# A change to a kernel

A Trainium2 kernel in Tile. Each change is traced through the code before it is run; then its result is given, and at the end why.

## The inputs

From the reference program:

~~~python
D_MODEL = 1024
BATCH = 1
SEQ = 1024
DEPTH = 1
HEAD_DIM = 64
SB_HEADS = D_MODEL // (2 * HEAD_DIM)
SWA_HEADS = D_MODEL // (2 * HEAD_DIM)
SWA_KV_HEADS = max(1, SWA_HEADS // 4)
SB_WIDTH = SB_HEADS * HEAD_DIM
SWA_WIDTH = SWA_HEADS * HEAD_DIM
SWA_KV_WIDTH = SWA_KV_HEADS * HEAD_DIM
MIX_WIDTH = SB_WIDTH + SWA_WIDTH
IN_COLS = 3 * SB_WIDTH + SWA_WIDTH + 2 * SWA_KV_WIDTH
BLOCK = 128
WINDOW = 128
REL_BUCKETS = 32
REL_MAX_DIST = 128
D_FF = -((-8 * D_MODEL) // (3 * 256)) * 256
ALPHA = (2 * DEPTH) ** 0.25
BETA_INIT = (8 * DEPTH) ** -0.25
LN_EPS = 1e-5
RMS_EPS = 1e-6
kernel_name = "stickbreak_swa_sink_hybrid_deepnorm"
_first_inputs = setup_inputs
_narrow_inputs = setup_inputs
_drawn_inputs = setup_inputs
def setup_inputs(seed: int = 0) -> dict:
    key = jax.random.key(seed)
    ks = jax.random.split(key, 16)
    f32 = jnp.float32
    n = lambda k, shape, s: jax.random.normal(k, shape, f32) * s
    return {
        "x": n(ks[0], (BATCH, SEQ, D_MODEL), 1.0),
        "ln_in_g": 1.0 + n(ks[1], (D_MODEL,), 0.02),
        "ln_in_b": n(ks[2], (D_MODEL,), 0.02),
        "w_in": n(ks[3], (DEPTH, D_MODEL, IN_COLS), D_MODEL ** -0.5),
        "sb_norm_g": 1.0 + n(ks[4], (DEPTH, SB_WIDTH), 0.02),
        "swa_norm_g": 1.0 + n(ks[5], (DEPTH, SWA_WIDTH), 0.02),
        "sinks": n(ks[6], (DEPTH, SWA_HEADS), 0.5),
        "rel_bias": n(ks[7], (REL_BUCKETS, SWA_HEADS), 0.5),
        "w_out": n(ks[8], (DEPTH, MIX_WIDTH, D_MODEL), MIX_WIDTH ** -0.5 * BETA_INIT),
        "ln1_g": 1.0 + n(ks[9], (DEPTH, D_MODEL), 0.02),
        "ln1_b": n(ks[10], (DEPTH, D_MODEL), 0.02),
        "w_gate_up": n(ks[11], (DEPTH, D_MODEL, 2 * D_FF), D_MODEL ** -0.5),
        "w_down": n(ks[12], (DEPTH, D_FF, D_MODEL), D_FF ** -0.5 * BETA_INIT),
        "ln2_g": 1.0 + n(ks[13], (DEPTH, D_MODEL), 0.02),
        "ln2_b": n(ks[14], (DEPTH, D_MODEL), 0.02),
    }
def setup_inputs(seed=0):
    import zlib
    import numpy as np
    out = dict(_first_inputs(seed))
    spreads = {}
    factors = {'sb_norm_g': 8.0,
     'swa_norm_g': 8.0,
     'sinks': 8.0,
     'ln1_g': 2.74,
     'ln1_b': 2.806,
     'ln2_g': 2.749,
     'ln2_b': 2.873}
    for name, (base, spread) in spreads.items():
        noise = np.random.default_rng([zlib.crc32(name.encode()), seed]).standard_normal(out[name].shape)
        drawn = base * np.exp(spread * noise) if base else spread * noise
        out[name] = __import__('jax').numpy.asarray(drawn.astype(out[name].dtype))
    for name, factor in factors.items():
        out[name] = (out[name] * factor).astype(out[name].dtype)
    return out
def setup_inputs(seed=0):
    out = dict(_narrow_inputs(seed))
    wider = {'sb_norm_g': 3.88, 'swa_norm_g': 3.75, 'ln2_g': 3.09, 'ln2_b': 3.09}
    for name, times in wider.items():
        mean = out[name].mean()
        out[name] = (mean + times * (out[name] - mean)).astype(out[name].dtype)
    return out
def setup_inputs(seed=0):
    import zlib
    import numpy as np
    out = dict(_drawn_inputs(seed))
    spreads = {}
    factors = {}
    for name, (base, spread) in spreads.items():
        noise = np.random.default_rng([zlib.crc32(name.encode()), seed]).standard_normal(out[name].shape)
        drawn = base * np.exp(spread * noise) if base else spread * noise
        out[name] = __import__('jax').numpy.asarray(drawn.astype(out[name].dtype))
    for name, factor in factors.items():
        out[name] = (out[name] * factor).astype(out[name].dtype)
    return out
~~~

## The kernel

This version passes the check below.

~~~python
import math
from contextlib import ExitStack
import numpy as np
import concourse.bacc as _bacc
import concourse.bass as bass
import concourse.tile as tile
from concourse import mybir
from concourse._compat import with_exitstack
from concourse.bass_utils import run_bass_kernel_spmd as _run
from concourse.masks import make_identity
F32 = mybir.dt.float32
F32R = mybir.dt.float32r
AF = mybir.ActivationFunctionType
ALU = mybir.AluOpType
AX = mybir.AxisListType
PSUM = bass.MemoryType.PSUM
DRAM = bass.MemoryType.DRAM
P = 128
S = 1024
D = 1024
KT = D // P
NT = S // P
HD = 64
NPAIR = 4
WINDOW = 128
BUCKETS = 32
MAX_DIST = 128
D_FF = 2816
NF = D_FF // P
KF = NF // 2
ALPHA = 2.0 ** 0.25
LN_EPS = 1e-5
RMS_EPS = 1e-6
SCALE = HD ** -0.5
BIG = -(2.0 ** 100)
SB = 4
AB = 5
ZB = 2
HPO = 60
def _f(ap):
    return ap.bitcast(F32)
@with_exitstack
def layer(ctx: ExitStack, tc: tile.TileContext, x, ln_in, w_sw, w_sb, norm_g,
          sinks, rel_bias, onehot, w_out, ln1, w_gu, w_down, ln2, out):
    nc = tc.nc
    pe, act, dve, pool, sp = nc.tensor, nc.scalar, nc.vector, nc.gpsimd, nc.sync
    cst = ctx.enter_context(tc.tile_pool(name="cst", bufs=1))
    dram = ctx.enter_context(tc.tile_pool(name="dram", bufs=1, space=DRAM))
    st = ctx.enter_context(tc.tile_pool(name="st", bufs=4))
    padl = ctx.enter_context(tc.tile_pool(name="padl", bufs=1)).tile([P, 56], F32, name="padl")
    padr = ctx.enter_context(tc.tile_pool(name="padr", bufs=1, side="right")).tile([P, 56], F32, name="padr")
    dve.memset(padl, 0.0)
    dve.memset(padr, 0.0)
    ident = cst.tile([P, P], F32, name="ident")
    make_identity(nc, ident)
    mhalf = cst.tile([P, 1], F32, name="mhalf")
    dve.memset(mhalf, -0.5)
    ones = cst.tile([P, 1], F32, name="ones")
    dve.memset(ones, 1.0)
    h_dram = [dram.tile([P, D], F32, name=f"h_dram{t}") for t in range(NT)]
    o_dram = [dram.tile([P, S], F32, name=f"o_dram{k}") for k in range(KT)]
    acc_dram = [dram.tile([P, D], F32, name=f"acc_dram{t}") for t in range(NT)]
    h1_dram = [dram.tile([P, D], F32, name=f"h1_dram{t}") for t in range(NT)]
    a_dram = [dram.tile([P, 7, 512], F32, name=f"a_dram{k}") for k in range(KF)]
    e_dram = dram.tile([8, 384], F32, name="e_dram")
    def split_w(raw, hi, lo):
        act.copy(hi, raw)
        pool.tensor_tensor(out=lo, in0=raw, in1=_f(hi), op=ALU.subtract)
    def split_ps(ps, hi, lo):
        act.copy(hi, ps)
        dve.tensor_tensor(out=lo, in0=ps, in1=_f(hi), op=ALU.subtract)
    def rpow(dst, var, scale, eps):
        dve.tensor_scalar(out=var, in0=var, scalar1=scale, scalar2=eps, op0=ALU.mult, op1=ALU.add)
        pool.tensor_tensor(out=dst, in0=var, in1=mhalf, op=ALU.pow)
    def ln_stats(xt, n=2):
        bst = st.tile([P, n, 6], F32, tag=f"bst{n}", name="bst")
        w = D // n
        for i in range(n):
            dve.bn_stats(out=bst[:, i, :], in_=xt[:, i * w:(i + 1) * w])
        mv = st.tile([P, 2], F32, tag="mv", name="mv")
        dve.bn_aggr(out=mv, in_=bst)
        rstd = st.tile([P, 1], F32, tag="rstd", name="rstd")
        rpow(rstd, mv[:, 1:2], 1.0, LN_EPS)
        return mv[:, 0:1], rstd
    def ln_apply(dst, xt, g, b, fast=False):
        mu, rstd = ln_stats(xt)
        if fast:
            dve.scalar_tensor_tensor(out=dst, in0=xt, scalar=mu, in1=g, op0=ALU.subtract, op1=ALU.mult)
            for i in range(2):
                h = slice(i * 512, i * 512 + 512)
                dve.scalar_tensor_tensor(out=dst[:, h], in0=dst[:, h], scalar=rstd, in1=b[:, h],
                                         op0=ALU.mult, op1=ALU.add)
            return
        nmu = st.tile([P, 1], F32, tag="nmu", name="nmu")
        dve.tensor_scalar(out=nmu, in0=mu, scalar1=-1.0, scalar2=None, op0=ALU.mult)
        for i in range(2):
            h = slice(i * 512, i * 512 + 512)
            act.activation(dst[:, h], xt[:, h], AF.Identity, bias=nmu)
            dve.scalar_tensor_tensor(out=dst[:, h], in0=dst[:, h], scalar=rstd, in1=g[:, h],
                                     op0=ALU.mult, op1=ALU.mult)
            pool.tensor_tensor(out=dst[:, h], in0=dst[:, h], in1=b[:, h], op=ALU.add)
    def bc_load(dst, src):
        sp.dma_start(dst, src.unsqueeze(0).broadcast_to([P, D]))
    def mm3(ps, ops):
        n = len(ops) * 3
        i = 0
        for sh, sl, mh, ml in ops:
            for a, b in ((sh, mh), (sh, ml), (sl, mh)):
                pe.matmul(ps, a, b, start=(i == 0), stop=(i == n - 1))
                i += 1
    r_stack = ExitStack()
    rp = r_stack.enter_context(tc.tile_pool(name="rp", bufs=4, side="right", reuse_waits="tile"))
    c1p = r_stack.enter_context(tc.tile_pool(name="c1p", bufs=4, side="right", reuse_waits="tile"))
    xh, xl = [], []
    for c in range(4):
        xh.append((c1p, rp)[c // 2].tile([P, KT, 256], F32R, tag="r", name=f"xh{c}"))
        xl.append((c1p, rp)[c // 2].tile([P, KT, 256], F32R, tag="r", name=f"xl{c}"))
    l_stack = ExitStack()
    ws = l_stack.enter_context(tc.tile_pool(name="ws", bufs=3, reuse_waits="tile"))
    def w_raw(src, shape=(P, KT, P)):
        raw = ws.tile(list(shape), F32, tag="raw", bufs=2, name="raw")
        sp.dma_start(raw, src)
        return raw
    def w_tiles(shape=(P, KT, P)):
        return (ws.tile(list(shape), F32R, tag="whi", name="whi"),
                ws.tile(list(shape), F32R, tag="wlo", name="wlo"))
    strips = [w_sw[s] for s in (4, 5, 0, 1, 2, 3)] + [w_sb[w * 4 + p] for p in range(NPAIR) for w in range(3)]
    loaded = []
    def strip(i, ahead=2):
        while len(loaded) < min(len(strips), i + ahead):
            i_ = len(loaded)
            raw = w_raw(strips[i_])
            hi, lo = (U([P, KT, P], "whu"), U([P, KT, P], "wlu")) if i_ == 3 else w_tiles()
            split_w(raw, hi, lo)
            loaded.append((hi, lo))
        return loaded[i]
    def ahead(gen):
        while True:
            with tc.high_priority(offset=HPO):
                v = next(gen, None)
            if v is None:
                return
            yield v
    def merge(a, ta, b, tb):
        a = ahead(a)
        ca = cb = 0.0
        while a is not None or b is not None:
            if b is None or (a is not None and ca / ta <= cb / tb):
                v = next(a, None)
                if v is None:
                    a = None
                else:
                    ca += v
            else:
                v = next(b, None)
                if v is None:
                    b = None
                else:
                    cb += v
    ub_stack = ExitStack()
    ub = ub_stack.enter_context(tc.tile_pool(name="ub", bufs=17, reuse_waits="tile"))
    bb_stack = ExitStack()
    bb = bb_stack.enter_context(tc.tile_pool(name="bb", bufs=2, side="right", reuse_waits="tile"))
    bps = ctx.enter_context(tc.tile_pool(name="bps", bufs=2, space=PSUM, reuse_waits="tile"))
    def U(shape, name, dt=F32R):
        return ub.tile(shape, dt, tag="u", name=name)
    def attile(shape, name, dt=F32R):
        return bb.tile(shape, dt, tag="at", bufs=AB, name=name)
    xts = {}
    def load_x(t):
        xts[t] = (attile if t < 5 else U)([P, D], f"x{t}", F32)
        for h in ((slice(0, 512), slice(512, D)) if t == 0 else (slice(0, D),)):
            sp.dma_start(xts[t][:, h], x[t * P:(t + 1) * P, h])
    row = U([1, D], "row", F32)
    sp.dma_start(row, ln_in[1].unsqueeze(0))
    load_x(0)
    g_in = U([P, D], "g_in", F32)
    b_in = U([P, D], "b_in", F32)
    bc_load(g_in, ln_in[0])
    load_x(1)
    row1 = cst.tile([1, P], F32, name="row1")
    dve.memset(row1, 1.0)
    for h in (slice(0, 512), slice(512, D)):
        ps = bps.tile([P, 512], F32, tag="pp", name="bc")
        pe.matmul(ps, row1, row[:, h], start=True, stop=True)
        act.copy(b_in[:, h], ps)
    sink = cst.tile([P, 8], F32, name="sink")
    nsink = cst.tile([P, 8], F32, name="nsink")
    sp.dma_start(sink, sinks.unsqueeze(0).broadcast_to([P, 8]))
    pool.tensor_scalar(out=nsink, in0=sink, scalar1=-1.0, scalar2=None, op0=ALU.mult)
    brk = bb.tile([P, 512], F32, tag="brk", bufs=1, name="brk")
    zero = cst.tile([P, 1], F32, name="zero")
    dve.memset(zero, 0.0)
    gT = cst.tile([P, KT], F32, name="gT")
    def build_bias():
        sp.dma_start(gT, norm_g)
        rb = cst.tile([BUCKETS + 1, 8], F32, name="rb")
        dve.memset(rb, BIG)
        sp.dma_start(rb[0:BUCKETS], rel_bias)
        oh = bb.tile([BUCKETS + 1, 384], F32, tag="s1", bufs=SB, name="oh")
        sp.dma_start(oh, onehot)
        pe_ = bps.tile([8, 384], F32, tag="av", name="pe_")
        pe.matmul(pe_, rb, oh, start=True, stop=True)
        es = bb.tile([8, 384], F32, tag="s1", bufs=SB, name="es")
        act.copy(es, pe_)
        act.dma_start(e_dram, es)
        dve.memset(brk, 0.0)
        pool.affine_select(out=brk[:, 512 - P:], in_=brk[:, 512 - P:], pattern=[[-1, P]], base=0,
                           channel_multiplier=1, compare_op=ALU.is_gt, fill=1.0)
    def load_bias(g):
        b = U([P, 4, 256], "bias", F32)
        sp.dma_start(b, bass.AP(tensor=e_dram.tensor, offset=e_dram.offset + 4 * g * 384,
                                ap=[[1, P], [384, 4], [1, 256]]))
        return b
    def entry(t):
        xt = xts.pop(t)
        ln_apply(xt, xt, g_in, b_in, t < 3)
        c, o = t // 2, (t % 2) * P
        for g in range(2):
            ps = bps.tile([P, 4, P], F32, tag="tr", name="trx")
            for i in range(4):
                k = 4 * g + i
                pe.transpose(ps[:, i, :], xt[:, k * P:(k + 1) * P], ident)
            split_ps(ps, xh[c][:, 4 * g:4 * g + 4, o:o + P], xl[c][:, 4 * g:4 * g + 4, o:o + P])
        act.mul(xt, xt, ALPHA)
        act.dma_start(h_dram[t], xt)
    def xmul(w, c0, nc_):
        hi, lo = w
        ps = bps.tile([P, nc_, 256], F32, tag="pp", name="pp")
        for h in range(nc_):
            mm3(ps[:, h, :], [(hi[:, k, :], lo[:, k, :], xh[c0 + h][:, k, :], xl[c0 + h][:, k, :])
                              for k in range(KT)])
        return ps.rearrange("p a b -> p (a b)"), slice(c0 * 256, (c0 + nc_) * 256)
    def put_k(ps, tok, kd, kl):
        for e in range(2):
            a, b = slice(e * 64, e * 64 + 64), slice(64 - e * 64, 128 - e * 64)
            act.copy(kd[e][a, tok], ps[a])
            act.copy(kd[e][b, tok], ps[a])
            dve.tensor_tensor(out=kl[e][a, tok], in0=ps[a], in1=_f(kd[e][a, tok]), op=ALU.subtract)
            sp.dma_start(_f(kl[e][b, tok]), _f(kl[e][a, tok]))
    def put_q(ps, tok, q, e, hi_row):
        r = slice(e * 64, e * 64 + 64)
        h, l = slice(hi_row, hi_row + 64), slice(64 - hi_row, 128 - hi_row)
        act.copy(q[h, tok], ps[r])
        dve.tensor_tensor(out=q[l, tok], in0=ps[r], in1=_f(q[h, tok]), op=ALU.subtract)
    def put_v(ps, c0, nc_, vts):
        n = 2 * nc_
        vr = ws.tile([P, n, P], F32, tag="raw", bufs=2, name="vr")
        dve.tensor_copy(vr.rearrange("p a b -> p (a b)"), ps)
        pv = bps.tile([P, n, 2, 64], F32, tag="pp", name="pv")
        for i in range(n):
            pe.transpose(pv[:, i], vr[:, i, :], ident)
        for e in range(2):
            split_ps(pv[:, :, e, :], vts[e][:, 2 * c0:2 * c0 + n, 0, :], vts[e][:, 2 * c0:2 * c0 + n, 1, :])
    def swa_q(g, i, q, c0, nc_):
        ps, tok = xmul(strip(2 + 2 * g + i), c0, nc_)
        for e in range(2):
            put_q(ps, tok, q[2 * i + e], e, 64 * g)
    def swa_project(g, q):
        for i in range(2):
            for c in range(2):
                swa_q(g, i, q, 2 * c, 2)
                yield 1.0
    def swa_attend(g, q, kd, kl, vts, bias):
        for n in range(NT):
            tok = slice(n * P, (n + 1) * P)
            nk = P if n == 0 else 2 * P
            kb = nk // P
            keys = slice((n + 1) * P - nk, (n + 1) * P)
            Ls = []
            nm = st.tile([P, 4], F32, tag="nm", name="nm")
            for i in range(2):
                ps = bps.tile([P, 2, nk], F32, tag="z", bufs=ZB, name="lg")
                for e in range(2):
                    j = 2 * i + e
                    pe.matmul(ps[:, e, :], q[j][:, tok], kd[g][:, keys], start=True, stop=False)
                    pe.matmul(ps[:, e, :], q[j][:, tok], kl[g][:, keys], start=False, stop=True)
                L = bb.tile([P, 2, nk], F32, tag=("s1", "s2")[i], bufs=SB, name="L")
                dve.scalar_tensor_tensor(out=L, in0=ps, scalar=SCALE,
                                         in1=bias[:, 2 * i:2 * i + 2, 0:nk][:, :, ::-1],
                                         op0=ALU.mult, op1=ALU.add)
                dve.tensor_reduce(out=nm[:, 2 * i:2 * i + 2], in_=L, axis=AX.X, op=ALU.max, negate=True)
                Ls.append(L)
            hs = slice(4 * g, 4 * g + 4)
            dve.tensor_tensor(out=nm, in0=nm, in1=nsink[:, hs], op=ALU.min)
            es = st.tile([P, 4], F32, tag="es", name="es")
            dve.tensor_tensor(out=es, in0=sink[:, hs], in1=nm, op=ALU.add)
            den = st.tile([P, 4], F32, tag="den", name="den")
            for j in range(4):
                act.activation(Ls[j // 2][:, j % 2, :], Ls[j // 2][:, j % 2, :], AF.Exp, bias=nm[:, j:j + 1],
                               accum_out=den[:, j:j + 1])
            act.activation(es, es, AF.Exp)
            dve.tensor_tensor(out=den, in0=den, in1=es, op=ALU.add)
            rd = st.tile([P, 4], F32, tag="rd", name="rd")
            dve.reciprocal(rd, den)
            for i in range(2):
                pool.tensor_tensor(out=Ls[i], in0=Ls[i],
                                   in1=rd[:, 2 * i:2 * i + 2].unsqueeze(2).broadcast_to([P, 2, nk]), op=ALU.mult)
            av = bps.tile([P, 4, P], F32, tag="av", name="av")
            for b in range(kb):
                at = attile([P, 2, 4, P], "at")
                ah, al = at[:, 0], at[:, 1]
                ps = bps.tile([P, 4, P], F32, tag="tr", name="trp")
                for j in range(4):
                    pe.transpose(ps[:, j, :], Ls[j // 2][:, j % 2, b * P:(b + 1) * P], ident)
                split_ps(ps, ah, al)
                v = vts[g][:, n - kb + 1 + b].rearrange("p a d -> p (a d)")
                pe.matmul(av, v, ah, start=(b == 0), stop=False)
                pe.matmul(av, v, al, start=False, stop=(b == kb - 1))
            oT = bb.tile([P, 2, P], F32, tag="oT", name="oT")
            for e in range(2):
                r = slice(e * 64, e * 64 + 64)
                act.copy(oT[r], av[64:128, e::2, :])
                dve.tensor_tensor(out=oT[r], in0=av[0:64, e::2, :], in1=oT[r], op=ALU.add)
            for i in range(2):
                act.dma_start(o_dram[4 + 2 * g + i][:, tok], oT[:, i, :])
            yield 1.0
    def sb_project(p, qs, kd, kl, vts):
        for w in range(3):
            for c in range(2):
                ps, tok = xmul(strip(6 + 3 * p + w), 2 * c, 2)
                if w == 0:
                    for e in range(2):
                        put_q(ps, tok, qs[e], e, 64 * e)
                elif w == 1:
                    put_k(ps, tok, kd, kl)
                else:
                    put_v(ps, 2 * c, 2, vts)
                yield 1.0
    def sb_unit(qs, kd, kl, e, qb, t0, t1, carry):
        w = (t1 - t0) * P
        keys = slice(t0 * P, t1 * P)
        tok = slice(qb * P, (qb + 1) * P)
        s1 = bb.tile([P, w], F32, tag="s1", bufs=SB, name="s1")
        s2 = bb.tile([P, w + 1], F32, tag="s2", bufs=SB, name="s2")
        ps = bps.tile([P, w], F32, tag="z", bufs=ZB, name="z")
        pe.matmul(ps, qs[:, tok], kd[:, keys], start=True, stop=False)
        pe.matmul(ps, qs[:, tok], kl[:, keys], start=False, stop=True)
        act.activation(s2[:, 0:w], ps, AF.Sigmoid, scale=-SCALE)
        act.activation(s1, ps, AF.Sigmoid, scale=SCALE)
        last = t1 - 1 == qb
        if last:
            pool.affine_select(out=s1[:, w - P:], in_=s1[:, w - P:], pattern=[[-1, P]], base=0,
                               channel_multiplier=1, compare_op=ALU.is_gt, fill=0.0)
        else:
            pool.tensor_copy(s2[:, w:w + 1], carry)
        dve.tensor_tensor_scan(s2[:, 0:w][:, ::-1], s2[:, 0:w][:, ::-1],
                               brk[:, 512 - w:][:, ::-1] if last else zero.broadcast_to([P, w]),
                               1.0 if last else carry, ALU.mult, ALU.max)
        m = w - 1 if last else w
        pool.tensor_tensor(out=s1[:, 0:m], in0=s1[:, 0:m], in1=s2[:, 1:m + 1], op=ALU.mult)
        if t0 > 0:
            carry = st.tile([P, 1], F32, tag="carry", bufs=6, name="carry")
            pool.tensor_copy(carry, s2[:, 0:1])
        return s1, carry
    def sb_attend(p, qs, kd, kl, vts):
        for c in range(4):
            oT = bb.tile([P, 256], F32, tag="oT", name="oT")
            for e in range(2):
                nb = 2 * c + 2
                av = bps.tile([P, 2, P], F32, tag="av", name="av")
                carry = [None, None]
                for t0, t1 in ([(0, nb)] if nb <= 4 else [(4, nb), (0, 4)]):
                    ats = [attile([P, 2, 2, 2, P], "at") for u in range(t0, t1, 2)]
                    for i in range(2):
                        qb = 2 * c + i
                        te = min(t1, qb + 1)
                        A, carry[i] = sb_unit(qs[e], kd[e], kl[e], e, qb, t0, te, carry[i])
                        m = te - t0
                        ps = bps.tile([P, m, P], F32, tag="tr", name="tra")
                        for j in range(m):
                            pe.transpose(ps[:, j, :], A[:, j * P:(j + 1) * P], ident)
                        for w in range(0, m, 2):
                            at, e_ = ats[w // 2], min(m, w + 2)
                            split_ps(ps[:, w:e_], at[:, 0, 0:e_ - w, i, :], at[:, 1, 0:e_ - w, i, :])
                        if i == 0:
                            yield float(m)
                    for t in range(t0, t1):
                        at = ats[(t - t0) // 2]
                        i0 = 1 if t == nb - 1 else 0
                        vt = vts[e][:, t].rearrange("p a d -> p (a d)")
                        first, fin = (t == (4 if nb > 4 else 0)), t == (3 if nb > 4 else nb - 1)
                        pe.matmul(av[:, i0:, :], vt, at[:, 0, t % 2, i0:, :], start=first, stop=False)
                        pe.matmul(av[:, i0:, :], vt, at[:, 1, t % 2, i0:, :], start=False, stop=fin)
                    if t0 == 0:
                        af = av.rearrange("p a b -> p (a b)")
                        r = slice(e * 64, e * 64 + 64)
                        act.copy(oT[r], af[64:128])
                        dve.tensor_tensor(out=oT[r], in0=af[0:64], in1=oT[r], op=ALU.add)
                        if e == 1:
                            act.dma_start(o_dram[p][:, c * 256:(c + 1) * 256], oT)
                    yield float(m)
    def wo_fill(k, hi, lo):
        raw = w_raw(w_out[k * P:(k + 1) * P, :], (P, D))
        act.activation(hi, raw, AF.Copy, scale=gT[:, k:k + 1])
        dve.scalar_tensor_tensor(out=lo, in0=raw, scalar=gT[:, k:k + 1], in1=_f(hi),
                                 op0=ALU.mult, op1=ALU.subtract)
    def out_load(g, c):
        m = U([P, 4, 256], "m", F32)
        for i in range(4):
            sp.dma_start(m[:, i, :], o_dram[4 * g + i][:, c * 256:(c + 1) * 256])
        mh, ml = w_tiles((P, 4, 256))
        split_w(m, mh, ml)
        act.activation(m, m, AF.Square)
        pool.tensor_tensor(out=m[:, 0:2], in0=m[:, 0:2], in1=m[:, 2:4], op=ALU.add)
        pool.tensor_tensor(out=m[:, 0], in0=m[:, 0], in1=m[:, 1], op=ALU.add)
        return mh, ml, m[:, 0]
    def out_proj(c, m, wo, acc):
        mh, ml, ss = m
        for i in range(2):
            t = 2 * c + i
            tok = slice(i * P, (i + 1) * P)
            pr = bps.tile([P, 1], F32, tag="pp", name="pr")
            pe.matmul(pr, ss[:, tok], ones, start=True, stop=True)
            var = st.tile([P, 1], F32, tag="var", name="var")
            dve.tensor_scalar(out=var, in0=pr, scalar1=1.0 / 512, scalar2=RMS_EPS, op0=ALU.mult, op1=ALU.add)
            r = st.tile([P, 1], F32, tag="r", name="r")
            pool.tensor_tensor(out=r, in0=var, in1=mhalf, op=ALU.pow)
            for d in range(2):
                ds = slice(d * 512, d * 512 + 512)
                ps = bps.tile([P, 512], F32, tag="pp", name="pc")
                mm3(ps, [(mh[:, k, tok], ml[:, k, tok], wo[k][0][:, ds], wo[k][1][:, ds]) for k in range(4)])
                dve.scalar_tensor_tensor(out=acc[i][:, ds], in0=ps, scalar=r, in1=acc[i][:, ds],
                                         op0=ALU.mult, op1=ALU.add)
            yield t, acc[i]
    def units():
        bias0 = load_bias(0)
        q0 = [U([P, S], "q") for _ in range(4)]
        kd = [U([P, S], "kd") for _ in range(2)]
        kl = [U([P, S], "kl") for _ in range(2)]
        vts = [U([P, NT, 2, 64], "v") for _ in range(2)]
        return bias0, q0, kd, kl, vts
    strip(0, 2)
    load_x(2)
    load_x(3)
    strip(2, 2)
    for t in range(4, NT):
        load_x(t)
    build_bias()
    bias0, q0, kd, kl, vts = units()
    att0 = swa_attend(0, q0, kd, kl, vts, bias0)
    entry(0)
    entry(1)
    for c in range(4):
        ps, tok = xmul(strip(0), c, 1)
        put_k(ps, tok, kd, kl)
        ps, tok = xmul(strip(1), c, 1)
        put_v(ps, c, 1, vts)
        if c < 3:
            entry(2 * c + 2)
            entry(2 * c + 3)
        swa_q(0, 0, q0, c, 1)
        swa_q(0, 1, q0, c, 1)
        if c > 0:
            next(att0)
            next(att0)
    bias1 = load_bias(1)
    q1 = [U([P, S], "q") for _ in range(4)]
    merge(att0, 2, swa_project(1, q1), 4)
    def sb_tiles():
        return ([U([P, S], "q") for _ in range(2)], [U([P, S], "kd") for _ in range(2)],
                [U([P, S], "kl") for _ in range(2)],
                [U([P, NT, 2, 64], "v") for _ in range(2)])
    cur = sb_tiles()
    merge(swa_attend(1, q1, kd, kl, vts, bias1), 8, sb_project(0, *cur), 6)
    for p in range(NPAIR - 1):
        nxt = sb_tiles()
        merge(sb_attend(p, *cur), 72, sb_project(p + 1, *nxt), 6)
        cur = nxt
    wo = []
    for k in range(4):
        w = c1p.tile([P, 2, D], F32R, tag="r", name=f"wo{k}")
        wo.append((w[:, 0], w[:, 1]))
    for k in range(4):
        wo_fill(4 + k, *wo[k])
    def load_acc(c, src):
        res = []
        for t in (2 * c, 2 * c + 1):
            res.append(U([P, D], "res", F32))
            sp.dma_start(res[-1], src[t])
        return res
    def c1_steps():
        ms = [out_load(1, 0), out_load(1, 1)]
        for c in range(4):
            for t, r in out_proj(c, ms[c], wo, load_acc(c, h_dram)):
                sp.dma_start(acc_dram[t], r)
                yield 1.0
            if c < 2:
                ms.append(out_load(1, c + 2))
    merge(sb_attend(NPAIR - 1, *cur), 72, c1_steps(), 8)
    bb_stack.close()
    tl = r_stack.enter_context(tc.tile_pool(name="tl", bufs=5, side="right", reuse_waits="tile"))
    wo = [(U([P, D], "woh"), U([P, D], "wol")) for k in range(4)]
    for k in range(4):
        wo_fill(k, *wo[k])
    g1 = U([P, D], "g1", F32)
    b1 = U([P, D], "b1", F32)
    bc_load(g1, ln1[0])
    bc_load(b1, ln1[1])
    def btile(pl, name):
        t = pl.tile([P, 4, 512], F32R, tag="r", name=name)
        return [(t[:, 0:4], 0)], [t[:, k] for k in range(4)]
    B = {}
    for pl, name in ((rp, "B11"), (rp, "B21"), (c1p, "B22"), (c1p, "T1"), (tl, "T2"), (tl, "T3")):
        B[name] = (btile(pl, name + "h"), btile(pl, name + "l"))
    t4 = [ws.tile([P, 2, 512], F32R, tag="raw", bufs=2, name="T4h") for i in range(2)]
    B["T4"] = (([(t4[0], 0), (t4[1], 2)], [t4[k // 2][:, k % 2] for k in range(4)]), btile(tl, "T4l"))
    def put_b(name, src, o):
        ps = bps.tile([P, 4, P], F32, tag="tr", name="trh")
        for i in range(4):
            pe.transpose(ps[:, i, :], src[:, i * P:(i + 1) * P], ident)
        (hw, _), (lw, _) = B[name]
        for hi, k0 in hw:
            n = hi.shape[1]
            act.copy(hi[:, :, o:o + P], ps[:, k0:k0 + n])
            dve.tensor_tensor(out=lw[0][0][:, k0:k0 + n, o:o + P], in0=ps[:, k0:k0 + n],
                              in1=_f(hi[:, :, o:o + P]), op=ALU.subtract)
    order = (0, 2, 1, 3)
    ms = {c: out_load(0, c) for c in order[:2]}
    hs = {}
    d0, d1 = slice(0, 512), slice(512, D)
    for n, c in enumerate(order):
        if n in (1, 2):
            ms[order[n + 1]] = out_load(0, order[n + 1])
        for t, h in out_proj(c, ms[c], wo, load_acc(c, acc_dram)):
            ln_apply(h, h, g1, b1, t == NT - 1)
            sp.dma_start(h1_dram[t], h)
            o = (t % 4) * P
            if t < 4:
                hs[t] = h
                put_b("B11", h[:, d0], o)
                put_b("B21", h[:, d1], o)
                continue
            h0 = hs.pop(t - 4)
            tt = U([P, 2, 512], "tt", F32)
            pool.tensor_tensor(out=h0[:, d0], in0=h[:, d0], in1=h0[:, d0], op=ALU.subtract)
            pool.tensor_tensor(out=tt[:, 0], in0=h[:, d1], in1=h0[:, d0], op=ALU.subtract)
            dve.tensor_tensor(out=tt[:, 1], in0=h[:, d1], in1=h[:, d0], op=ALU.subtract)
            pool.tensor_tensor(out=h0[:, d1], in0=h0[:, d1], in1=tt[:, 0], op=ALU.subtract)
            put_b("B22", h[:, d1], o)
            put_b("T2", tt[:, 0], o)
            put_b("T3", tt[:, 1], o)
            put_b("T1", h0[:, d0], o)
            put_b("T4", h0[:, d1], o)
    RIGHT = {"P1": "B11", "P2": "B21", "P3": "B22", "P4": "T4", "P5": "T1", "P6": "T2", "P7": "T3"}
    BANK = {"P1": "z", "P2": "z", "P6": "av", "P7": "pp", "P4": "pp", "P5": "tr", "P3": "tr"}
    USE = ("P1", "P6", "P2", "P7", "P5", "P4", "P3")
    fs = [f for i in range(KF) for f in (i, KF + i)]
    seq = [(fs[0], "P1"), (fs[1], "P1"), (fs[0], "P2"), (fs[1], "P2"), (fs[0], "P6"), (fs[0], "P7")]
    seq += [(fs[0], n) for n in ("P5", "P4", "P3")] + [(fs[1], n) for n in ("P6", "P7", "P5", "P4", "P3")]
    for f in fs[2:]:
        seq += [(f, n) for n in USE]
    raws, wts, left = {}, {}, {}
    fw = None
    def new(tag, shape, dt=F32, bufs=1):
        if fw is None:
            return U(shape, tag, dt)
        return fw.tile(shape, dt, tag=tag, bufs=bufs, name=tag)
    def raw_of(f, j):
        if (f, j) not in raws:
            raws[f, j] = new(("gr", "ur")[j], [P, KT, P], bufs=2 - j)
            sp.dma_start(raws[f, j], w_gu[(f, j)])
        return raws[f, j]
    def left_of(f, name):
        g = raw_of(f, 0)
        if name in ("P1", "P2"):
            return g[:, 0:4] if name == "P1" else g[:, 4:8]
        u = raw_of(f, 1)
        if f not in left:
            s = new("s", [P, 2, 4, P], bufs=2), new("s", [P, 2, 4, P], bufs=2)
            dve.tensor_tensor(out=s[0][:, 0], in0=u[:, 0:4], in1=u[:, 4:8], op=ALU.add)
            dve.tensor_tensor(out=s[0][:, 1], in0=s[0][:, 0], in1=g[:, 0:4], op=ALU.subtract)
            dve.tensor_tensor(out=s[1][:, 0], in0=g[:, 0:4], in1=u[:, 0:4], op=ALU.subtract)
            dve.tensor_tensor(out=s[1][:, 1], in0=g[:, 4:8], in1=s[0][:, 1], op=ALU.subtract)
            left[f] = {"P5": s[0][:, 0], "P6": s[0][:, 1], "P7": s[1][:, 0], "P3": s[1][:, 1], "P4": u[:, 4:8]}
        return left[f][name]
    def prepare(i):
        while len(wts) < min(len(seq), i):
            j = len(wts)
            src = left_of(*seq[j])
            if fw is not None and j % 2:
                w = fw.tile([P, 2, 4, P], F32R, tag="w", bufs=6, name="w")
            else:
                w = ws.tile([P, 2, 4, P], F32R, tag=("whi", "wlo")[j // (1 if fw is None else 2) % 2], name="w")
            split_w(src, w[:, 0], w[:, 1])
            wts[j] = w
    def block(ps, i, start, stop):
        w = wts[i]
        (_, bh), (_, bl) = B[RIGHT[seq[i][1]]]
        n = 0
        for k in range(4):
            for a, b in ((w[:, 0, k], bh[k]), (w[:, 0, k], bl[k]), (w[:, 1, k], bh[k])):
                pe.matmul(ps, a, b, start=(start and n == 0), stop=(stop and n == 11), skip_group_check=True)
                n += 1
    banks, tmps, acts = {}, {}, {}
    def spill(k, a, b):
        s = [new("act", [P, 2, 512], bufs=4) for i in range(2)]
        pool.tensor_tensor(out=s[0][:, 0], in0=a[:, 1], in1=b[:, 1], op=ALU.add)
        pool.tensor_tensor(out=s[0][:, 1], in0=s[0][:, 0], in1=a[:, 0], op=ALU.subtract)
        pool.tensor_tensor(out=s[1][:, 0], in0=a[:, 0], in1=a[:, 1], op=ALU.subtract)
        pool.tensor_tensor(out=s[1][:, 1], in0=b[:, 0], in1=s[0][:, 1], op=ALU.subtract)
        act.dma_start(a_dram[k][:, 1:3], b)
        act.dma_start(a_dram[k][:, 3:5], s[0])
        act.dma_start(a_dram[k][:, 5:7], s[1])
    def gate_up(i):
        f, name = seq[i]
        first = name in ("P1", "P6", "P7", "P5")
        if first:
            banks[f, BANK[name]] = bps.tile([P, 512], F32, tag=BANK[name], name="pgu")
        ps = banks[f, BANK[name]]
        block(ps, i, first, name in ("P2", "P6", "P4", "P3"))
        if name == "P1":
            tmps[f] = new("t", [P, 2, 512], bufs=2)
            act.copy(tmps[f][:, 0], ps)
            return
        u2, u3 = tmps[f][:, 0], tmps[f][:, 1]
        if name == "P2":
            acts[f] = new("act", [P, 2, 512], bufs=4)
        a = acts.get(f)
        add = lambda out, x: dve.tensor_tensor(out=out, in0=x, in1=ps, op=ALU.add)
        if name == "P2":
            act.activation(a[:, 0], ps, AF.Silu)
        elif name == "P6":
            add(u2, u2)
        elif name == "P7":
            add(u3, u2)
        elif name == "P5":
            add(u3, u3)
        elif name == "P4":
            add(a[:, 1], u2)
            dve.tensor_tensor(out=a[:, 0], in0=a[:, 0], in1=a[:, 1], op=ALU.mult)
        else:
            add(u2, u2)
            act.activation(a[:, 1], u2, AF.Silu)
            dve.tensor_tensor(out=a[:, 1], in0=a[:, 1], in1=u3, op=ALU.mult)
            if f < KF:
                act.dma_start(a_dram[f][:, 0:1], a[:, 0:1])
            else:
                spill(f - KF, acts.pop(f - KF), acts.pop(f))
    prepare(6)
    raws.clear()
    left.clear()
    ub_stack.close()
    fw = l_stack.enter_context(tc.tile_pool(name="fw", bufs=1, reuse_waits="tile"))
    for i in range(len(seq)):
        prepare(i + 6)
        gate_up(i)
    def split_to(w, src, eng):
        act.copy(w[:, 0], src)
        eng.tensor_tensor(out=w[:, 1], in0=src, in1=_f(w[:, 0]), op=ALU.subtract)
        return w
    def down(pd, k, a, b, first, end, ts=range(4)):
        for t in ts:
            tok = slice(t * P, t * P + P)
            n = 0
            for x, y in ((a[:, 0, tok], b[:, 0]), (a[:, 0, tok], b[:, 1]), (a[:, 1, tok], b[:, 0])):
                pe.matmul(pd[t], x, y, start=(first and k == 0 and n == 0),
                          stop=(end and k == KF - 1 and n == 2), skip_group_check=True)
                n += 1
    def down_banks(tags):
        return [bps.tile([P, 512], F32, tag=tags[t // 2], name="pd") for t in range(4)]
    EARLY = 4
    pz = down_banks(("z", "av"))
    for k in range(EARLY):
        r = fw.tile([P, 2, 512], F32, tag="gr", bufs=2, name="r")
        sp.dma_start(r[:, 0], a_dram[k][:, 0])
        sp.dma_start(r[:, 1], w_down[k * P:(k + 1) * P, d0])
        a, b = [split_to(fw.tile([P, 2, 512], F32R, tag="w", bufs=6, name="w"), r[:, i], (pool, dve)[i])
                for i in range(2)]
        down(pz, k, a, b, True, False)
    r_stack.close()
    dr = ctx.enter_context(tc.tile_pool(name="dr", bufs=4, side="right", reuse_waits="tile"))
    def load_r(src):
        r = dr.tile([P, 512], F32, tag="ar", bufs=8, name="ar")
        sp.dma_start(r, src)
        return r
    def parts(tag, src, eng, pl=None, bufs=4):
        return split_to((pl or dr).tile([P, 2, 512], F32R, tag=tag, bufs=bufs, name=tag), src, eng)
    for k in range(EARLY, KF):
        a = parts("ahl", load_r(a_dram[k][:, 0]), pool)
        b = parts("bhl", load_r(w_down[k * P:(k + 1) * P, d0]), dve)
        down(pz, k, a, b, True, False)
    uu = dr.tile([P, 4, 512], F32, tag="uu", bufs=1, name="uu")
    for t in range(4):
        act.copy(uu[:, t], pz[t])
    l_stack.close()
    with tc.tile_pool(name="dn", bufs=4, reuse_waits="tile") as dn:
        bq = {}
        def load_b(f, h):
            if f not in bq:
                bq[f] = dn.tile([P, D], F32, tag="bq", bufs=2 * KF, name="bq")
            d = slice(h * 512, h * 512 + 512)
            sp.dma_start(bq[f][:, d], w_down[f * P:(f + 1) * P, d])
        def right(name, k):
            b11, b12 = bq[k][:, d0], bq[k][:, d1]
            if name == "P1":
                return b11
            if name == "P5":
                dve.tensor_tensor(out=b11, in0=b12, in1=b11, op=ALU.subtract)
                return b11
            b21, b22 = bq[KF + k][:, d0], bq[KF + k][:, d1]
            if name in ("P2", "P3"):
                return b21 if name == "P2" else b22
            x = dr.tile([P, 512], F32, tag="tx", bufs=2, name="tx")
            if name == "P7":
                dve.tensor_tensor(out=x, in0=b22, in1=b12, op=ALU.subtract)
            elif name == "P6":
                dve.tensor_tensor(out=x, in0=b12, in1=b11, op=ALU.subtract)
                dve.tensor_tensor(out=x, in0=b22, in1=x, op=ALU.subtract)
            else:
                dve.tensor_tensor(out=x, in0=b22, in1=b11, op=ALU.subtract)
                dve.tensor_tensor(out=x, in0=b21, in1=x, op=ALU.subtract)
            return x
        LEFT = {"P2": 1, "P4": 2, "P5": 3, "P6": 4, "P7": 5, "P3": 6}
        h = {}
        for k in range(KF):
            for f, i in ((k, 0), (k, 1), (KF + k, 1)):
                load_b(f, i)
        for name in ("P6", "P2", "P7", "P5", "P4", "P3"):
            first, last, end = name in ("P6", "P7", "P5"), name == "P3", name in ("P2", "P6", "P4", "P3")
            if name == "P5":
                pz = down_banks(("z", "av"))
            elif first:
                pt = down_banks(("pp", "tr"))
            ps = pz if name in ("P2", "P5", "P3") else pt
            held = []
            for k in range(KF):
                if name == "P6":
                    load_b(KF + k, 0)
                    if k == 0:
                        for t in (0, 4, 1, 5, 2, 6, 3, 7):
                            h[t] = dr.tile([P, D], F32, tag="h", bufs=NT, name="h")
                            sp.dma_start(h[t], h1_dram[t])
                keep = last and k > 2
                ra = load_r(a_dram[k][:, LEFT[name]])
                if keep:
                    held.append((k, parts("bq", ra, pool, dn, 2 * KF), parts("bq", right(name, k), dve, dn, 2 * KF)))
                else:
                    down(ps, k, parts("ahl", ra, pool), parts("bhl", right(name, k), dve), first, end)
            if name == "P5":
                g2 = dr.tile([P, D], F32, tag="g2", bufs=1, name="g2")
                b2 = dr.tile([P, D], F32, tag="b2", bufs=1, name="b2")
                bc_load(g2, ln2[0])
                bc_load(b2, ln2[1])
            def scaled(dst, src, c=1.0):
                dve.scalar_tensor_tensor(out=dst, in0=dst, scalar=c, in1=src, op0=ALU.mult, op1=ALU.add)
            def one(t):
                ot = dn.tile([P, D], F32, tag="ot", bufs=2, name="ot")
                rows = slice(t * P, (t + 1) * P)
                if t != 3:
                    ln_apply(ot, h[t], g2, b2)
                    sp.dma_start(out[rows, :], ot)
                    return
                mu, rstd = ln_stats(h[t], 4)
                for x in (d0, d1):
                    dve.scalar_tensor_tensor(out=ot[:, x], in0=h[t][:, x], scalar=mu, in1=g2[:, x],
                                             op0=ALU.subtract, op1=ALU.mult)
                for x, q in ((d0, act), (d1, sp)):
                    dve.scalar_tensor_tensor(out=ot[:, x], in0=ot[:, x], scalar=rstd, in1=b2[:, x],
                                             op0=ALU.mult, op1=ALU.add)
                    q.dma_start(out[rows, x], ot[:, x])
            for t in range(4):
                for k, a, b in held:
                    down(ps, k, a, b, first, end, (t,))
                if name == "P6":
                    dve.tensor_tensor(out=uu[:, t], in0=uu[:, t], in1=ps[t], op=ALU.add)
                    for dst in (h[t][:, d1], h[4 + t][:, d0], h[4 + t][:, d1]):
                        scaled(dst, uu[:, t], ALPHA)
                elif name == "P2":
                    scaled(h[t][:, d0], ps[t], ALPHA)
                elif name in ("P7", "P5"):
                    scaled(h[4 + t][:, d1], ps[t])
                elif name == "P4":
                    scaled(h[4 + t][:, d0], ps[t])
                    one(4 + t)
                else:
                    scaled(h[t][:, d1], ps[t])
                    one(t)
def _onehot():
    m = np.arange(384)
    dist = m - 127
    valid = (dist >= 0) & (dist < WINDOW)
    d = np.maximum(dist, 0)
    exact = BUCKETS // 2
    large = exact + (np.log(np.maximum(d, 1).astype(np.float32) / np.float32(exact))
                     / np.float32(math.log(MAX_DIST / exact)) * (BUCKETS - exact)).astype(np.int32)
    bucket = np.where(d < exact, d, np.minimum(large, BUCKETS - 1))
    oh = np.zeros((BUCKETS + 1, 384), np.float32)
    oh[bucket[valid], m[valid]] = 1.0
    oh[BUCKETS, ~valid] = 1.0
    return oh
def _strips(w):
    n = w.shape[1] // P
    return np.ascontiguousarray(w.reshape(KT, P, n, P).transpose(2, 1, 0, 3))
def kernel(**inputs):
    a = {k: np.asarray(v) for k, v in inputs.items()}
    w_in = a["w_in"][0]
    gu = _strips(a["w_gate_up"][0])
    arrays = {
        "x": np.ascontiguousarray(a["x"][0]),
        "ln_in": np.stack([a["ln_in_g"], a["ln_in_b"]]),
        "w_sw": _strips(w_in[:, 1536:]),
        "w_sb": _strips(w_in[:, :1536]),
        "norm_g": np.ascontiguousarray(
            np.concatenate([a["sb_norm_g"][0], a["swa_norm_g"][0]]).reshape(KT, P).T),
        "sinks": np.ascontiguousarray(a["sinks"][0]),
        "rel_bias": np.ascontiguousarray(a["rel_bias"]),
        "onehot": _onehot(),
        "w_out": np.ascontiguousarray(a["w_out"][0]),
        "ln1": np.stack([a["ln1_g"][0], a["ln1_b"][0]]),
        "w_gu": np.ascontiguousarray(np.stack([gu[:NF], gu[NF:]], axis=1)),
        "w_down": np.ascontiguousarray(a["w_down"][0]),
        "ln2": np.stack([a["ln2_g"][0], a["ln2_b"][0]]),
    }
    nc = _bacc.Bacc("TRN2", target_bir_lowering=False, num_devices=1)
    args = [nc.dram_tensor(f"in_{k}", v.shape, mybir.dt.from_np(v.dtype), kind="ExternalInput").ap()
            for k, v in arrays.items()]
    args.append(nc.dram_tensor("out_0", (S, D), F32, kind="ExternalOutput").ap())
    with tile.TileContext(nc, schedule_with_timeline_sim=True) as tc:
        layer(tc, *args)
    r = _run(nc, [{f"in_{k}": v for k, v in arrays.items()}], core_ids=[0])
    return r.results[0]["out_0"].reshape(1, S, D)
~~~

## The check

Each version is built for the chip and then run in the instruction-level simulator with its race detector on. The run must end, and the outputs must be finite and agree with the reference within bounds. A version can fail by a data race, a semaphore race, a deadlock, NaN or inf, wrong values, a read of memory that it has not written, or a refusal by the build. The simulator fills memory that was never written with NaN and refuses most reads of bytes that still belong to an earlier tile. Tile gives a tile its slot at its first write; tiles of one tag take their slots in the order in which the code first writes them, while other ready work may be reordered; a deadlock over slots is found when the kernel is built.

## Change 1, to the kernel above

~~~diff
--- before.py
+++ after.py
@@ -39,11 +39,25 @@
 HPO = 60
 def _f(ap):
     return ap.bitcast(F32)
+class Ordered:
+    def __init__(self, tc):
+        self.tc, self.eng, self.on, self.last = tc, tc.nc.tensor, False, None
+    def _queue(self, ins):
+        if self.on and self.last is not None:
+            self.tc.add_manual_dep(
+                ins.ins, self.last.name,
+                mybir.DependencyInfo(mybir.DependencyClass.NoSync, mybir.DependencyReason.DATA),
+                reason="traced order")
+        self.last = ins.ins
+    def matmul(self, *a, **k):
+        self._queue(self.eng.matmul(*a, **k))
+    def transpose(self, *a, **k):
+        self._queue(self.eng.transpose(*a, **k))
 @with_exitstack
 def layer(ctx: ExitStack, tc: tile.TileContext, x, ln_in, w_sw, w_sb, norm_g,
           sinks, rel_bias, onehot, w_out, ln1, w_gu, w_down, ln2, out):
     nc = tc.nc
-    pe, act, dve, pool, sp = nc.tensor, nc.scalar, nc.vector, nc.gpsimd, nc.sync
+    pe, act, dve, pool, sp = Ordered(tc), nc.scalar, nc.vector, nc.gpsimd, nc.sync
     cst = ctx.enter_context(tc.tile_pool(name="cst", bufs=1))
     dram = ctx.enter_context(tc.tile_pool(name="dram", bufs=1, space=DRAM))
     st = ctx.enter_context(tc.tile_pool(name="st", bufs=4))
@@ -515,41 +529,20 @@
             act.copy(hi[:, :, o:o + P], ps[:, k0:k0 + n])
             dve.tensor_tensor(out=lw[0][0][:, k0:k0 + n, o:o + P], in0=ps[:, k0:k0 + n],
                               in1=_f(hi[:, :, o:o + P]), op=ALU.subtract)
-    order = (0, 2, 1, 3)
-    ms = {c: out_load(0, c) for c in order[:2]}
-    hs = {}
-    d0, d1 = slice(0, 512), slice(512, D)
-    for n, c in enumerate(order):
-        if n in (1, 2):
-            ms[order[n + 1]] = out_load(0, order[n + 1])
-        for t, h in out_proj(c, ms[c], wo, load_acc(c, acc_dram)):
-            ln_apply(h, h, g1, b1, t == NT - 1)
-            sp.dma_start(h1_dram[t], h)
-            o = (t % 4) * P
-            if t < 4:
-                hs[t] = h
-                put_b("B11", h[:, d0], o)
-                put_b("B21", h[:, d1], o)
-                continue
-            h0 = hs.pop(t - 4)
-            tt = U([P, 2, 512], "tt", F32)
-            pool.tensor_tensor(out=h0[:, d0], in0=h[:, d0], in1=h0[:, d0], op=ALU.subtract)
-            pool.tensor_tensor(out=tt[:, 0], in0=h[:, d1], in1=h0[:, d0], op=ALU.subtract)
-            dve.tensor_tensor(out=tt[:, 1], in0=h[:, d1], in1=h[:, d0], op=ALU.subtract)
-            pool.tensor_tensor(out=h0[:, d1], in0=h0[:, d1], in1=tt[:, 0], op=ALU.subtract)
-            put_b("B22", h[:, d1], o)
-            put_b("T2", tt[:, 0], o)
-            put_b("T3", tt[:, 1], o)
-            put_b("T1", h0[:, d0], o)
-            put_b("T4", h0[:, d1], o)
     RIGHT = {"P1": "B11", "P2": "B21", "P3": "B22", "P4": "T4", "P5": "T1", "P6": "T2", "P7": "T3"}
-    BANK = {"P1": "z", "P2": "z", "P6": "av", "P7": "pp", "P4": "pp", "P5": "tr", "P3": "tr"}
     USE = ("P1", "P6", "P2", "P7", "P5", "P4", "P3")
     fs = [f for i in range(KF) for f in (i, KF + i)]
-    seq = [(fs[0], "P1"), (fs[1], "P1"), (fs[0], "P2"), (fs[1], "P2"), (fs[0], "P6"), (fs[0], "P7")]
-    seq += [(fs[0], n) for n in ("P5", "P4", "P3")] + [(fs[1], n) for n in ("P6", "P7", "P5", "P4", "P3")]
-    for f in fs[2:]:
+    seq = [(f, n) for pair in (fs[:2], fs[2:3]) for n in ("P1", "P2") for f in pair]
+    EARLY_GU = len(seq)
+    for f in fs[:3]:
+        seq += [(f, n) for n in ("P6", "P7", "P5", "P4", "P3")]
+    for f in fs[3:]:
         seq += [(f, n) for n in USE]
+    def bank_of(f, name):
+        if f in fs[:3]:
+            mine = "av" if f == fs[2] else "z"
+            return {"P6": "pp", "P7": "tr", "P4": "tr"}.get(name, mine)
+        return {"P1": "z", "P2": "z", "P6": "av", "P7": "pp", "P4": "pp", "P5": "tr", "P3": "tr"}[name]
     raws, wts, left = {}, {}, {}
     fw = None
     def new(tag, shape, dt=F32, bufs=1):
@@ -579,7 +572,7 @@
             j = len(wts)
             src = left_of(*seq[j])
             if fw is not None and j % 2:
-                w = fw.tile([P, 2, 4, P], F32R, tag="w", bufs=6, name="w")
+                w = fw.tile([P, 2, 4, P], F32R, tag="w", bufs=5, name="w")
             else:
                 w = ws.tile([P, 2, 4, P], F32R, tag=("whi", "wlo")[j // (1 if fw is None else 2) % 2], name="w")
             split_w(src, w[:, 0], w[:, 1])
@@ -592,9 +585,9 @@
             for a, b in ((w[:, 0, k], bh[k]), (w[:, 0, k], bl[k]), (w[:, 1, k], bh[k])):
                 pe.matmul(ps, a, b, start=(start and n == 0), stop=(stop and n == 11), skip_group_check=True)
                 n += 1
-    banks, tmps, acts = {}, {}, {}
+    banks, tmps, acts, uts = {}, {}, {}, []
     def spill(k, a, b):
-        s = [new("act", [P, 2, 512], bufs=4) for i in range(2)]
+        s = [new("act", [P, 2, 512], bufs=5) for i in range(2)]
         pool.tensor_tensor(out=s[0][:, 0], in0=a[:, 1], in1=b[:, 1], op=ALU.add)
         pool.tensor_tensor(out=s[0][:, 1], in0=s[0][:, 0], in1=a[:, 0], op=ALU.subtract)
         pool.tensor_tensor(out=s[1][:, 0], in0=a[:, 0], in1=a[:, 1], op=ALU.subtract)
@@ -602,25 +595,36 @@
         act.dma_start(a_dram[k][:, 1:3], b)
         act.dma_start(a_dram[k][:, 3:5], s[0])
         act.dma_start(a_dram[k][:, 5:7], s[1])
+    def silu_first(f):
+        acts[f] = new("act", [P, 2, 512], bufs=5)
+        act.activation(acts[f][:, 0], banks[f, "P1"], AF.Silu)
     def gate_up(i):
         f, name = seq[i]
         first = name in ("P1", "P6", "P7", "P5")
         if first:
-            banks[f, BANK[name]] = bps.tile([P, 512], F32, tag=BANK[name], name="pgu")
-        ps = banks[f, BANK[name]]
+            banks[f, name] = bps.tile([P, 512], F32, tag=bank_of(f, name), name="pgu")
+        ps = banks[f, {"P2": "P1", "P4": "P7", "P3": "P5"}.get(name, name)]
         block(ps, i, first, name in ("P2", "P6", "P4", "P3"))
         if name == "P1":
-            tmps[f] = new("t", [P, 2, 512], bufs=2)
-            act.copy(tmps[f][:, 0], ps)
+            if f in fs[:3]:
+                if f != fs[1]:
+                    uts.append(ws.tile([P, 2, 512], F32, tag=("whi", "wlo")[len(uts)], name="ut"))
+                tmps[f] = [uts[-1][:, fs.index(f) % 2]]
+            else:
+                t = new("t", [P, 2, 512], bufs=2)
+                tmps[f] = [t[:, 0], t[:, 1]]
+            act.copy(tmps[f][0], ps)
             return
-        u2, u3 = tmps[f][:, 0], tmps[f][:, 1]
         if name == "P2":
-            acts[f] = new("act", [P, 2, 512], bufs=4)
+            if f not in fs[:3]:
+                silu_first(f)
+            return
+        if len(tmps[f]) == 1 and name == "P7":
+            tmps[f].append(new("t", [P, 2, 512], bufs=2)[:, 1])
+        u2, u3 = tmps[f][0], tmps[f][-1]
         a = acts.get(f)
         add = lambda out, x: dve.tensor_tensor(out=out, in0=x, in1=ps, op=ALU.add)
-        if name == "P2":
-            act.activation(a[:, 0], ps, AF.Silu)
-        elif name == "P6":
+        if name == "P6":
             add(u2, u2)
         elif name == "P7":
             add(u3, u2)
@@ -637,12 +641,53 @@
                 act.dma_start(a_dram[f][:, 0:1], a[:, 0:1])
             else:
                 spill(f - KF, acts.pop(f - KF), acts.pop(f))
-    prepare(6)
+    def normed(t, h):
+        ln_apply(h, h, g1, b1, t == NT - 1)
+        sp.dma_start(h1_dram[t], h)
+        if t < 4:
+            return lambda: (put_b("B11", h[:, d0], t * P), put_b("B21", h[:, d1], t * P))
+        h0 = U([P, D], "h0", F32)
+        sp.dma_start(h0, h1_dram[t - 4])
+        tt = U([P, 2, 512], "tt", F32)
+        pool.tensor_tensor(out=h0[:, d0], in0=h[:, d0], in1=h0[:, d0], op=ALU.subtract)
+        pool.tensor_tensor(out=tt[:, 0], in0=h[:, d1], in1=h0[:, d0], op=ALU.subtract)
+        dve.tensor_tensor(out=tt[:, 1], in0=h[:, d1], in1=h[:, d0], op=ALU.subtract)
+        pool.tensor_tensor(out=h0[:, d1], in0=h0[:, d1], in1=tt[:, 0], op=ALU.subtract)
+        def put():
+            for name, x in (("B22", h[:, d1]), ("T1", h0[:, d0]), ("T3", tt[:, 1]), ("T2", tt[:, 0]),
+                            ("T4", h0[:, d1])):
+                put_b(name, x, (t - 4) * P)
+        return put
+    d0, d1 = slice(0, 512), slice(512, D)
+    ms = [out_load(0, 0), out_load(0, 1)]
+    put, early = None, 0
+    pe.on = True
+    for c in range(4):
+        if c in (1, 2):
+            ms.append(out_load(0, c + 1))
+        for t, h in out_proj(c, ms[c], wo, load_acc(c, acc_dram)):
+            nxt = normed(t, h)
+            if t > 4:
+                prepare(early + 3)
+                gate_up(early)
+                early += 1
+            if put is not None:
+                put()
+            put = nxt
+    while early < EARLY_GU:
+        prepare(early + 3)
+        gate_up(early)
+        early += 1
+    prepare(EARLY_GU + 5)
+    put()
+    pe.on = False
     raws.clear()
     left.clear()
     ub_stack.close()
     fw = l_stack.enter_context(tc.tile_pool(name="fw", bufs=1, reuse_waits="tile"))
-    for i in range(len(seq)):
+    for f in (fs[0], fs[1], fs[2]):
+        silu_first(f)
+    for i in range(EARLY_GU, len(seq)):
         prepare(i + 6)
         gate_up(i)
     def split_to(w, src, eng):
@@ -665,7 +710,7 @@
         r = fw.tile([P, 2, 512], F32, tag="gr", bufs=2, name="r")
         sp.dma_start(r[:, 0], a_dram[k][:, 0])
         sp.dma_start(r[:, 1], w_down[k * P:(k + 1) * P, d0])
-        a, b = [split_to(fw.tile([P, 2, 512], F32R, tag="w", bufs=6, name="w"), r[:, i], (pool, dve)[i])
+        a, b = [split_to(fw.tile([P, 2, 512], F32R, tag="w", bufs=5, name="w"), r[:, i], (pool, dve)[i])
                 for i in range(2)]
         down(pz, k, a, b, True, False)
     r_stack.close()
~~~

### Trace

1. The hunks in order.
 - `Ordered` wraps `nc.tensor`. While `on` is true, each matmul or transpose gets a NoSync edge from the previous one.
 - The norm/transpose loop that used `order = (0, 2, 1, 3)` is removed.
 - `seq` is rebuilt, `EARLY_GU = len(seq)` is added, and `bank_of` replaces `BANK`.
 - Tag `w` in `fw` goes from 6 to 5 slots, at two places in the code. Tag `act` goes from 4 to 5.
 - `gate_up` keys banks by product name, puts early copies in `ws` tiles `ut` (tags whi, wlo), and delays SiLU through `silu_first`.
 - A new loop over c = 0..3 interleaves `out_proj`, `normed`, early `gate_up`, and a `put` delayed by one token block. The tag `u` pool stays at `bufs=17`.

2. `Ordered`. Both methods forward to the engine, and every `pe.` call in `layer` is a matmul or transpose, so no method is missing. `make_identity(nc, ident)` does not use the wrapper. `last` is updated even while `on` is false, so the first ordered instruction follows the last one traced before it. The edge is between instructions of one engine, and the Trainium skill (TensorE) says matmuls start and complete in program order. The edge points backward in trace order, so it makes no cycle by itself. It does forbid any transpose from passing an earlier-traced matmul.

3. `seq`. `fs` = 0, 11, 1, 12, ... The first pair gives (0,P1), (11,P1), (0,P2), (11,P2), then (1,P1), (1,P2), so `EARLY_GU` = 6. Each of the first three f then gets P6, P7, P5, P4, P3, so all seven products appear once per f. P1+P2, P7+P4 and P5+P3 share a bank through the `.get` map, the same sums as before.

4. PSUM slots. Tag z has 2 slots: f=0 P1 and f=11 P1. The next z tile is f=0 P5, traced after `silu_first(0)`, the last reader of the first. Tag av holds f=1 P1 in one slot while no other early tile uses av. Tags pp and tr stay free for `out_proj` and `put_b`. P7 on tr takes a slot that its P4 finishes, while P6 uses pp and P5 uses z (av for f=1). Live tiles never exceed two per tag. Does starting P5 in z erase a sum that is still needed? `silu_first` for all three f is traced before the second loop, so no.

5. `act` slots. After `silu_first` three are live. The spill at f=11 adds two, making 5 of 5. At f=12, tiles 1 and 12 plus two new ones make 4. Slots come from a free pool rather than a rotation, so f=1 may keep its slot. In `fw`, one 4 KiB `w` slot is exchanged for one 4 KiB `act` slot, so space is unchanged.

6. `ws` slots, 3 each of whi and wlo. At t = 5, whi holds the c=3 `mh`, w0 and w2: 3. `ut` comes after `block` has finished with w0: 3 again. At t = 7 w4 follows the last read of `mh`: `ut`, w2, w4. This closes.

7. Readiness of the right operands. The first early block (t = 5) is P1 and reads B11. Columns of t = 3 are filled by the `put()` run in iteration t = 4, so B11 and B21 are complete. In `normed`, `h0` is reloaded from `h1_dram[t - 4]`, which was stored four blocks earlier, and the DMA dependency is tracked by Tile. This closes.

8. Tag `u` slots, 17 in all: does the new loop stay within them? Before it, `wo` takes 8 (`woh`, `wol` for four k) and `g1`, `b1` two: 10 held until c = 3.
 - `ms` adds m0, m1: 12. c=0: `load_acc` adds res0, res1: 14. After t = 1, m0 and res0 are finished: 12.
 - c=1: m2, res2, res3: 15. After t = 3: 10 + m2 + res3 = 12.
 - c=2: `out_load(0, 3)` gives m3, then res4, res5: 15.
 - t = 4: `h0` makes 16, `tt` makes 17. Exactly full. Then `put()` for t = 3 frees res3: 16.
 - t = 5: `out_proj` finishes m2: 15. `normed(5)` adds `h0` and `tt`: 17. These are 8 wo, g1, b1, m3, {res4, h0, tt} and {res5, h0, tt}.

9. Still in iteration t = 5, the code reads
 `if t > 4: prepare(early + 3)` / `gate_up(early)`
 and only afterwards `if put is not None: put()`. With early = 0, `prepare(3)` calls `left_of(0, "P1")`, then `raw_of(0, 0)`, then `new("gr", ...)`. `fw` is None, so this is `U(...)`: an 18th tag `u` tile, whose first write is `sp.dma_start(raws[f, j], ...)`. seq[1] needs a 19th, for f = 11.

10. Can one of the 17 be released without the 18th?
 - res4, its `h0` and `tt` are read by the transposes of t = 4's `put()`, traced after `gate_up(0)`. With `pe.on = True`, those transposes are chained behind the matmuls of `gate_up(0)`. Those matmuls read w0, which `split_w` makes from the missing `gr` tile. That is a circle.
 - res5, its `h0` and `tt` are read by a still later `put()`.
 - m3 (`ss`) and the 8 `wo` tiles are read by c = 3's `out_proj` matmuls, later in the same chain.
 - `g1` and `b1` are read by `normed(6)`, which needs those matmuls.
 So no slot comes free.

11. Is the count of 17 sound against the old loop? There, at n = 1, t = 4: 10, two m, two kept `hs`, two res, and `tt` = 17. It fitted exactly, and its `prepare(6)` ran only after every `out_proj`, when `wo`, `g1` and `b1` were finished. The new code moves the `gr` loads inside that window. Could another reader order help? Without the chain, the scheduler could run the t = 4 transposes first. The NoSync edges remove that freedom.

12. Weighing. Banks, `act`, `ws` and operand readiness close. The tag `u` demand of 18 against 17 does not, and the PE chain makes it hold on every schedule. Nothing found is met earlier. The forecast is a slot deadlock found at the build, around the first `gr` load in iteration t = 5.

Verdict before the run: it deadlocks (chance of passing: 4 in 100).

### Result

The version deadlocked.

~~~text
DeadlockException: Deadlock detected!
Tile gr_6703 (needed by I-6704, InstDMACopy from kernel.py::555) is waiting for a slot of tag 'u' of pool 'ub' (bufs=17); all of that tag's slots are held by b1_6249, g1_6248, h0_6624, h0_6696, m_6557, res_6569, res_6571, tt_6626, tt_6698, woh_6224, woh_6226, woh_6228, woh_6230, wol_6225, wol_6227, wol_6229, wol_6231.
If the tiles on a line above must be live at the same time, raise bufs= for their tag or give some of them another tag.
  line 864, in kernel: with tile.TileContext(nc, schedule_with_timeline_sim=True) as tc:
~~~

## Trying a fix

Steps 9 and 10 found it: gr_6703 is f = 0's weight load for gate_up(0), the 18th tile of 17. Slots res_6569, h0_6624 and tt_6626 wait for the t = 4 put(), chained behind that product. Tracing put() first frees three without enlarging the pool.

~~~diff
--- before.py
+++ after.py
@@ -668,11 +668,11 @@
         for t, h in out_proj(c, ms[c], wo, load_acc(c, acc_dram)):
             nxt = normed(t, h)
+            if put is not None:
+                put()
+            put = nxt
             if t > 4:
                 prepare(early + 3)
                 gate_up(early)
                 early += 1
-            if put is not None:
-                put()
-            put = nxt
     while early < EARLY_GU:
         prepare(early + 3)
~~~

At t = 5 put() leaves 14 tiles and two gr loads make 16. For c = 3, res6 is the 17th; res7 waits for t = 5's put(), which needs only out_proj(6) and gate_up(0). Then res7, h0 and tt make 17. The new risk is w10, a fourth whi tile beside ut, w6 and w8, but block 6 can free w6 without fw. Another hidden wait remains possible; passing looks likely. Chance of passing: 80 in 100.

The patched version passed the check.

The patched version passed the check; it was not run on a chip. The pass confirms that tracing `put()` before the early product ends the deadlock with 17 slots and the PE chain intact. The patch cures the fault for the check. It gives up the early product as work queued ahead of the previous block's transposes. "needs only out_proj(6) and gate_up(0)" is too narrow: that `put()` also reads the tiles of `normed(5)`. "The new risk is w10" is wrong in one word: `prepare(EARLY_GU + 5)` asks for w10 in change 1 as well, so the patch does not bring that wait. Starting the early products only at t = 7, behind the last `out_proj`, would likely be another place to mend.

## Why change 1 failed

A slot comes free only after the last reader of its tile. A reader chained on one engine behind work that waits for a new tile of the same full tag cannot free its slot for that tile, and when every holder's last reader waits for that work, directly or through other work, no slot ever comes free. The first half of the rule comes from Tile's slot releases, since the message names only the holders; the second comes from the edges that `Ordered` adds. Before the change, the first `prepare` was traced after the last `put_b` of the loop, so no transpose there had to follow a weight load that waited for its slot.

On a chip. The build stops while the instructions are being ordered, so no program exists and nothing reaches a chip.

The trace in hindsight. Steps 8 to 10 decided it, and they hold: the message lists step 8's holders, and the patched version passes once the order of step 9 is turned round. Step 11's "It fitted exactly" holds too. Its remark that the scheduler could run the t = 4 transposes first without the chain was not run, since the patched version keeps the chain. The failing build stopped before the first early product, so it tested little of steps 4 to 7; the patched version ran through the lines that they treat and passed. Step 6's count stops at t = 7 and misses w10, a fourth whi tile beside `ut`, w6 and w8; the pass shows that it got its slot.

To carry over. When loads into a full tag are moved earlier and a forced engine order is added, count the tag's live tiles at the new load, and check that some holder's last reader is not chained behind work that needs that load.
